# Sequence block with SSM, convolution, layer norm and top-two mixture of experts

A Trainium2 kernel in Tile, and a series of changes to it. Each change is traced through the code, then its result is given.

The kernel runs a state-space branch and a 31-tap convolution branch, projects them, normalises the tokens and routes each token to two of 32 experts. The router ranks the experts by token count, and each entry of `GROUPS` packs the tokens of one to four ranks into the 128 rows of one tile, with anything above the packed capacity left to a loop under `tc.If(most > 0)`. For each group GPSIMD gathers token rows into `gx`, TensorE transposes them into `xt`, `up` accumulates into `gu` in PSUM, `act` applies the gated activation and `down` feeds `ob`, which is scattered to `y_dram`. Weights come in six parts per member through `ring`, a list of `NRING` tiles that `ring_load` overwrites in rotation. Tracked reads and writes of each tile order the engines, and a pool slot passes to its next tile only when every access to the earlier tile is done.

## The inputs

The reference program's inputs, by name, type and shape:

~~~text
x: float32 [1, 512, 2048]
p: float32 [1, 1, 512, 256]
w_in: float32 [1, 2048, 3072]
b_in: float32 [1, 3072]
lam_re: float32 [1, 64, 64]
lam_im: float32 [1, 64, 64]
log_dt: float32 [1, 64]
ssm_b_re: float32 [1, 64, 64, 16]
ssm_b_im: float32 [1, 64, 64, 16]
ssm_c_re: float32 [1, 64, 16, 64]
ssm_c_im: float32 [1, 64, 16, 64]
ssm_d: float32 [1, 1024]
w_glu: float32 [1, 1024, 1024]
b_glu: float32 [1, 1024]
w_dw: float32 [1, 31, 1024]
b_dw: float32 [1, 1024]
conv_ln_g: float32 [1, 1024]
conv_ln_b: float32 [1, 1024]
w_o: float32 [1, 2048, 2048]
b_o: float32 [1, 2048]
ln1_g: float32 [1, 2048]
ln1_b: float32 [1, 2048]
w_rg: float32 [1, 2048, 4]
b_rg: float32 [1, 4]
w_re: float32 [1, 2048, 32]
b_re: float32 [1, 32]
w_gate: float32 [1, 32, 2048, 256]
w_up: float32 [1, 32, 2048, 256]
w_down: float32 [1, 32, 256, 2048]
ln2_g: float32 [1, 2048]
ln2_b: float32 [1, 2048]
w_p: float32 [1, 256, 2048]
w_pg: float32 [1, 2048, 2048]
b_pg: float32 [1, 2048]
ln3_g: float32 [1, 2048]
ln3_b: float32 [1, 2048]
~~~

## The kernel

This version passes the check below. Parts that the changes do not touch are left out, as marked.

~~~python
import math
from contextlib import ExitStack
import concourse.bass as bass
import concourse.tile as tile
from concourse import mybir
from concourse.masks import make_identity
FT = mybir.dt.float32
FR = mybir.dt.float32r
I32 = mybir.dt.int32
AF = mybir.ActivationFunctionType
OP = mybir.AluOpType
AX = mybir.AxisListType
PSUM = bass.MemoryType.PSUM
DRAM = bass.MemoryType.DRAM
P = 128
D = 2048
S = 512
KD = D // P
NB = 8
NN = S // NB
NG = 64
CH = 16
GT = 8
NT = S // P
NE = 32
FH = 256
ALPHA = 2.0 ** 0.25
EPS = 1e-5
GELU = 2.0 * math.sqrt(2.0 / math.pi)
MAGIC = 12582912.0
# ... lines 31 to 36 left out
BIG = 1.0e30
FIXED = (3, 23, 2, 11)
GROUPS = [(32, [(28, 1), (29, 1), (30, 1), (31, 1)]), (128, [(0, 4)]), (32, [(2, 3), (14, 1)]), (128, [(1, 4)]),
          (32, [(3, 3), (15, 1)]), (64, [(5, 2), (6, 2)]), (32, [(4, 3), (13, 1)]), (64, [(7, 2), (8, 2)]),
          (64, [(9, 2), (10, 2)]), (64, [(11, 2), (12, 2)]), (32, [(16, 1), (17, 1), (18, 1), (19, 1)]),
          (32, [(20, 1), (21, 1), (22, 1), (23, 1)]), (32, [(24, 1), (25, 1), (26, 1), (27, 1)])]
NGR = len(GROUPS)
NM = max(len(m) for _, m in GROUPS)
NP = NM * NGR
NRING = 17
NOV = 4
def build(tc, I, out, dbg=None, stages=9):
    nc = tc.nc
    V = nc.vector
    A = nc.scalar
    G = nc.gpsimd
    T = nc.tensor
    dbg = dbg or {}
    top = ExitStack()
    cpool = top.enter_context(tc.tile_pool(reuse_waits="tile", name="cpool", bufs=1))
    rpool = top.enter_context(tc.tile_pool(reuse_waits="tile", name="rpool", bufs=1))
    dpool = top.enter_context(tc.tile_pool(reuse_waits="tile", name="dpool", bufs=1, space=DRAM))
    def dump(name, ap, sel=None):
        if name in dbg:
            nc.sync.dma_start(dbg[name] if sel is None else sel(dbg[name]), ap)
    turn = [0]
    def raw_load(src):
        t = rpool.tile([P, 2048], FT, name="raw", tag="raw", bufs=2)
        nc.sync.dma_start(t, src)
        return t
    def split(hi, lo, src, eng=V):
        A.copy(hi, src)
        eng.tensor_tensor(lo, src, hi.bitcast(FT), op=OP.subtract)
    def hsplit(pool, src, bufs, eng=V):
        hi = pool.tile([P, 1024], FR, name="whi", tag="whi", bufs=bufs)
        lo = pool.tile([P, 1024], FR, name="wlo", tag="wlo", bufs=bufs)
        split(hi, lo, src, eng)
        return hi, lo
    def wsplit(pool, raw, bufs, engs=(V, V)):
        return [hsplit(pool, raw[:, 1024 * q:1024 * q + 1024], bufs, engs[q]) for q in range(2)]
    def ahead(makers, n):
        made, left = [], list(makers)
        while left or made:
            while left and len(made) < (n if isinstance(n, int) else n[0]):
                made.append(left.pop(0)())
            yield made.pop(0)
    def mm3(ps, lh, ll, rh, rl, start, stop):
        T.matmul(ps, lh, rh, start=start, stop=False)
        T.matmul(ps, lh, rl, start=False, stop=False)
        T.matmul(ps, ll, rh, start=False, stop=stop)
    def const(name, shape, dtype=FT, src=None):
        t = cpool.tile(shape, dtype, name=name)
        if src is not None:
            A.dma_start(t, I[src])
        return t
    class Carve:
        def __init__(self, t):
            self.t, self.n = t, 0
        def tile(self, shape, dtype=FT, name=None, bufs=1):
            n = 1
            for d in shape[1:]:
                n *= d
            v = self.t[:, self.n:self.n + n]
            self.n += n
            if dtype != FT:
                v = v.bitcast(dtype)
            if len(shape) == 3:
                v = v.rearrange("p (a b) -> p a b", b=shape[2])
            elif len(shape) == 4:
                v = v.rearrange("p (a b c) -> p a b c", b=shape[2], c=shape[3])
            elif len(shape) == 5:
                v = v.rearrange("p (a b c d) -> p a b c d", b=shape[2], c=shape[3], d=shape[4])
            return v
    def exp_parts(pool, x, shape, tag):
        def w(nm, dt=FT):
            return pool.tile(shape, dt, name=f"{tag}{nm}")
# ... lines 113 to 125 left out
    def exp_of(pool, dst, x, shape, tag):
        h, s2 = exp_parts(pool, x, shape, tag)
        V.scalar_tensor_tensor(dst, h, 1.0, s2, op0=OP.add, op1=OP.mult)
    def rsqrt(pool, v, tag, n=1):
        def w(nm, dt=FT):
            return pool.tile([P, n], dt, name=f"ln{nm}", tag=f"{tag}{nm}", bufs=2)
# ... lines 132 to 146 left out
    def ln_stats(pool, stats, tag):
        mv = pool.tile([P, 2], FT, name="lnmv", tag=f"{tag}mv", bufs=2)
        V.bn_aggr(mv, stats)
        return mv[:, 0:1], rsqrt(pool, mv[:, 1:2], tag)
    def layer_norm(dst, t, mean, rstd, gain, bias):
        V.scalar_tensor_tensor(t, t, mean, gain, op0=OP.subtract, op1=OP.mult)
        V.scalar_tensor_tensor(dst, t, rstd, bias, op0=OP.mult, op1=OP.add)
    def row(pool, name, tag=None):
        t = pool.tile([P, D], FT, name=name, tag=tag or name)
        A.dma_start(t, I[name].broadcast_to([P, D]))
        return t
    def slot_hot(hot, iof, pos):
        V.tensor_tensor(hot, iof.unsqueeze(1).broadcast_to([P, 2 * NT, P]),
                        pos.unsqueeze(2).broadcast_to([P, 2 * NT, P]), op=OP.is_equal)
    def slot_rows(dst, hot, z, val, lp, n):
        for k in range(2 * NT):
            T.matmul(lp[:, 0:n], hot[:, k], val[:, k], start=k == 0, stop=k == 2 * NT - 1)
        V.tensor_scalar(z, lp[:, 0:n], 0.0, 1.0e6, op0=OP.is_equal, op1=OP.mult)
        V.scalar_tensor_tensor(z, lp[:, 0:n], -1.0, z, op0=OP.add, op1=OP.add)
        V.tensor_copy(dst, z)
    def slot_weights(dst, hot, vw, lw, n):
        for k in range(2 * NT):
            T.matmul(lw[:, 0:n], hot[:, k], vw[:, k], start=k == 0, stop=k == 2 * NT - 1)
        V.tensor_copy(dst, lw[:, 0:n])
    ident = cpool.tile([P, P], FT, name="ident")
    make_identity(nc, ident)
    h_dram = dpool.tile([S, D], FT, name="h_dram")
    p_dram = dpool.tile([NT, 4, P, 512], FT, name="p_dram")
    y_dram = [dpool.tile([2 * S, D // 2], FT, name=f"y_dram{c}") for c in range(2)]
    s12 = cpool.tile([P, 72], FT, name="s12")
    tab = cpool.tile([P, 2 * NP + 1], I32, name="tab")
    sv_dram = dpool.tile([P, 6 * NT], FT, name="sv_dram")
    ov_dram = dpool.tile([P, NOV, 3 * NP], I32, name="ov_dram")
    sl0 = cpool.tile([P, 2 * NGR], I32, name="sl0")
    wt0 = cpool.tile([P, NGR], FT, name="wt0")
    z_dram = [dpool.tile([P, S], FT, name=f"z_dram{j}") for j in range(8)]
    c_dram = [dpool.tile([P, S], FT, name=f"c_dram{j}") for j in range(8)]
    wstk = top.enter_context(ExitStack())
    wA = wstk.enter_context(tc.tile_pool(reuse_waits="tile", name="wA", bufs=1, side="right"))
    cstk = top.enter_context(ExitStack())
    cvp = cstk.enter_context(tc.tile_pool(reuse_waits="tile", name="cvp", bufs=1, side="right"))
    hcs = []
    def conv_taps(ct, acc=None):
        spill = acc is None
        if spill:
            acc = cvp.tile([P, S], FT, name="acc", bufs=2)
        hc = hcs[ct]
        V.tensor_scalar(acc, hc[:, 0:S], wdw[:, ct, 0:1], bdw[:, ct:ct + 1], op0=OP.mult, op1=OP.add)
        for k in range(1, 31):
            V.scalar_tensor_tensor(acc, hc[:, k:k + S], wdw[:, ct, k:k + 1], acc, op0=OP.mult, op1=OP.add)
        if spill:
            nc.sync.dma_start(c_dram[ct], acc)
    psA_ = ExitStack()
    psA = psA_.enter_context(tc.tile_pool(reuse_waits="tile", name="psA", bufs=1, space=PSUM))
    bturn = {"ops": 0, "htp": 0}
    def bank(name, bufs=1):
        if name in bturn:
            n = bturn[name]
            bturn[name] += 1
            name, bufs = (("zp", 4) if n % 5 < 4 else ("xp", 1)) if name == "ops" else (("wps", "kps")[n % 2], 1)
        return psA.tile([P, 512], FT, name=name, tag=name, bufs=bufs)
    if True:
        with ExitStack() as s2:
            xpool = s2.enter_context(tc.tile_pool(reuse_waits="tile", name="xpool", bufs=1))
            vstk = ExitStack()
            tpool = vstk.enter_context(tc.tile_pool(reuse_waits="tile", name="tpool", bufs=1))
            xh = xpool.tile([P, KD, S], FR, name="xh")
            xl = xpool.tile([P, KD, S], FR, name="xl")
            def load_x(c):
                r = raw_load(I["xT"][c])
                rv = r.rearrange("p (k t) -> p k t", k=4)
                split(xh[:, 4 * c:4 * c + 4, :], xl[:, 4 * c:4 * c + 4, :], rv)
# ... lines 219 to 226 left out
            b_in = cvp.tile([P, 24], FT, name="b_in")
            A.dma_start(b_in, I["b_in"])
            dsk = tpool.tile([P, 8], FT, name="dsk")
            A.dma_start(dsk, I["ssm_d"])
            wdw = cvp.tile([P, 8, 31], FT, name="wdw")
            A.dma_start(wdw, I["w_dw"])
            bdw = cvp.tile([P, 8], FT, name="bdw")
            A.dma_start(bdw, I["b_dw"])
            sig = tpool.tile([P, 1], FT, name="sig")
            V.memset(sig[0:64], 1.0)
            V.memset(sig[64:128], -1.0)
            one = tpool.tile([P, 1], FT, name="one")
            V.memset(one, 1.0)
            hpi = tpool.tile([P, 1], FT, name="hpi")
            V.memset(hpi, math.pi / 2)
            setup = ExitStack()
            spool = setup.enter_context(tc.tile_pool(reuse_waits="tile", name="spool", bufs=1))
            def st(name, n=1, pool=None):
                return (pool or spool).tile([P, n, NG], FT, name=name)
# ... lines 246 to 258 left out
            ang = spool.tile([P, 7, NG], FT, name="ang")
# ... lines 260 to 272 left out
            ka = spool.tile([P, 7, NG], FT, name="ka")
# ... lines 274 to 278 left out
            sn = spool.tile([P, 7, NG], FT, name="sn")
            cs = spool.tile([P, 7, NG], FT, name="cs")
# ... lines 281 to 288 left out
            Lr = tpool.tile([P, NG, 9], FT, name="Lr")
            Li = tpool.tile([P, NG, 9], FT, name="Li")
# ... lines 291 to 315 left out
            tl = spool.tile([P, NG, 4], FT, name="tl")
# ... lines 317 to 329 left out
            Cb = tpool.tile([P, 8, 4, 6], FT, name="Cb")
            Sb = tpool.tile([P, 8, 4, 6], FT, name="Sb")
# ... lines 332 to 337 left out
            vpool = vstk.enter_context(tc.tile_pool(reuse_waits="tile", name="vpool", bufs=2))
            E = G
            def ssm_tables(ft):
                g0 = GT * ft
                gs = slice(g0, g0 + GT)
                ba, bb, ca, cb = (vpool.tile([P, GT, CH], FT, name=n, bufs=1) for n in ("ba", "bb", "ca", "cb"))
# ... lines 344 to 349 left out
                bw = tpool.tile([P, GT, 2 * CH], FT, name="bw")
                sm = tpool.tile([P, GT, CH], FT, name="sm")
# ... lines 352 to 359 left out
                big = tpool.tile([P, GT, CH, NB], FT, name="big")
                def table(dst, x, y, ts):
                    sh = [P, GT, CH, NB]
                    lr = Lr[:, gs, ts].unsqueeze(2).broadcast_to(sh)
                    li = Li[:, gs, ts].unsqueeze(2).broadcast_to(sh)
                    E.tensor_tensor(dst, lr, x.unsqueeze(3).broadcast_to(sh), op=OP.mult)
                    E.tensor_tensor(big, li, y.unsqueeze(3).broadcast_to(sh), op=OP.mult)
                    E.tensor_tensor(dst, dst, big, op=OP.subtract)
                wt = tpool.tile([P, GT, CH, NB], FT, name="wt")
                table(wt, bw[:, :, 0:CH], bw[:, :, CH:], slice(7, None, -1))
                t1 = vpool.tile([P, GT, CH, NB], FT, name="t1", bufs=2)
                table(t1, ca, cb, slice(1, 9))
                wx = vpool.tile([P, GT, P], FT, name="wx", bufs=1)
# ... lines 373 to 383 left out
                kpad = tpool.tile([P, 2, 7 * CH + P], FT, name="kpad")
                G.memset(kpad[:, :, 0:7 * CH], 0.0)
                A.copy(kpad[:, :, 7 * CH:], kp[:, 0:2 * P].rearrange("p (c n) -> p c n", c=2))
                kd = dpool.tile([GT, CH, 7 * CH + P], FT, name=f"kd{ft}")
                for j in range(4):
                    A.dma_start(kd.rearrange("(c j) h n -> j h c n", c=2)[j], kpad[32 * j:32 * j + CH])
                mr = tpool.tile([P, GT, P], FT, name="mr")
# ... lines 391 to 393 left out
                mt = vpool.tile([P, GT, P], FT, name="mt", bufs=2)
                A.copy(mt.rearrange("p g (h i) -> p g i h", i=NB), mr.rearrange("p g (i h) -> p g i h", i=NB))
                pc = vpool.tile([P, GT, NN], FT, name="pc", bufs=2)
                pz = vpool.tile([P, GT, NN], FT, name="pz", bufs=2)
                cc = tpool.tile([P, 4, NN], FT, name="cc")
                ss = tpool.tile([P, 4, NN], FT, name="ss")
                tm = tpool.tile([P, 4, NN // 2], FT, name="tm")
# ... lines 401 to 420 left out
                co = vpool.tile([P, GT, NN], FT, name="co", bufs=2)
# ... lines 422 to 424 left out
            def flat(t):
                return t.rearrange("p g n -> p (g n)")
            def ssm_tile(ft, u, tabs):
                wx, t1, mt, pc, pz, co = tabs
                ud = dpool.tile([GT, P, NN], FT, name=f"ud{ft}")
                A.dma_start(ud.rearrange("g (h i) n -> (g h) (i n)", i=NB), u)
                ut = vpool.tile([P, GT, NN], FT, name="ut", bufs=2)
                A.dma_start(ut, ud.rearrange("g q n -> q g n"))
                xp = bank("xp")
                def x_mm(g):
                    T.matmul(xp[:, g * NN:(g + 1) * NN], wx[:, g], ut[:, g], start=True, stop=True)
                    if g == GT - 1:
                        scan()
                def scan():
                    xs = vpool.tile([P, S], FT, name="xs", bufs=2)
                    A.copy(xs[0:64], xp[64:128])
                    A.copy(xs[64:128], xp[0:64])
                    xr = vpool.tile([P, S], FT, name="xr", bufs=1)
# ... lines 443 to 445 left out
                    sc = vpool.tile([P, S], FT, name="sc", bufs=1)
# ... lines 447 to 454 left out
                def y_mm(yp, sc, g):
                    o = g * NN
                    T.matmul(yp[:, o:o + NN], mt[:, g], ut[:, g], start=True, stop=False)
                    T.matmul(yp[:, o + 1:o + NN], t1[:, g].rearrange("p h t -> p (h t)"),
                             sc[:, o:o + NN - 1], start=False, stop=True)
                    if g == GT - 1:
                        activate(yp)
                def activate(yp):
                    yb = vpool.tile([P, GT, NN], FT, name="yb", tag="xr", bufs=1)
                    A.copy(flat(yb), yp)
                    yd = dpool.tile([GT, P, NN], FT, name=f"yd{ft}")
                    A.dma_start(yd.rearrange("g q n -> q g n"), yb)
                    yc = vpool.tile([P, S], FT, name="yc", bufs=1)
# ... lines 468 to 470 left out
                    gl = vpool.tile([P, S], FT, name="gl", tag="xs", bufs=2)
# ... lines 472 to 478 left out
            def conv_gate(ct, pv, pg):
                sg = cvp.tile([P, S], FT, name="sg", bufs=1)
                A.activation(sg, pg, AF.Sigmoid, bias=b_in[:, 16 + ct:17 + ct])
                hc = cvp.tile([P, 30 + S], FT, name="hc", bufs=3)
                G.memset(hc[:, 0:30], 0.0)
                V.scalar_tensor_tensor(hc[:, 30:].rearrange("p (n i) -> p i n", i=NB),
                                       pv.rearrange("p (i n) -> p i n", i=NB), b_in[:, 8 + ct:9 + ct],
                                       sg.rearrange("p (i n) -> p i n", i=NB), op0=OP.add, op1=OP.mult)
                return hc
            slot = [0]
            waiting = []
            def later(n, fns):
                waiting.extend((slot[0] + n, fn) for fn in fns)
            def w_in_mm(hl):
                ps = bank("zp", 4)
                for k in range(KD):
                    wh, wl = hl[k // 8]
                    sl = slice(k % 8 * P, (k % 8 + 1) * P)
                    mm3(ps, wh[:, sl], wl[:, sl], xh[:, k], xl[:, k], k == 0, k == KD - 1)
                    if waiting and waiting[0][0] <= slot[0]:
                        waiting.pop(0)[1]()
                return ps
            gates = {}
            tabs = {}
            for s_, f in enumerate(order):
                slot[0] = s_
                if s_ == 22:
# ... lines 506 to 508 left out
                    lp_ = lstk.enter_context(tc.tile_pool(reuse_waits="tile", name="lnp", bufs=1, side="right"))
                    gstk = ExitStack()
                    gp_ = gstk.enter_context(tc.tile_pool(reuse_waits="tile", name="gp", bufs=1, side="right"))
                    hcv = lp_.tile([P, 8, S], FT, name="hcv")
                    zraw = gp_.tile([P, 8, S], FT, name="zraw")
                    zh = gp_.tile([P, 8, S], FR, name="zh")
                    zl = gp_.tile([P, 8, S], FR, name="zl")
# ... lines 516 to 524 left out
                if kind == 0:
                    u = vpool.tile([P, S], FT, name="u", bufs=3)
# ... lines 527 to 539 left out
    if True:
        y2 = s1.enter_context(tc.tile_pool(reuse_waits="tile", name="y2", bufs=1))
        yhl = [[y2.tile([P, KD, 2 * P], FR, name=f"y{a}{g}") for a in "hl"] for g in range(2)]
        def split_tokens(k, src):
            for g in range(2):
                split(yhl[g][0][:, k], yhl[g][1][:, k], src[:, g * 2 * P:(g + 1) * 2 * P], V)
        conv_taps(7, hcv[:, 7])
        lng = lp_.tile([P, 8], FT, name="lng")
        A.dma_start(lng, I["conv_ln_g"])
        lnb = lp_.tile([P, 8], FT, name="lnb")
        A.dma_start(lnb, I["conv_ln_b"])
        bgl = lp_.tile([P, 8], FT, name="bgl")
        A.dma_start(bgl, I["b_glu"])
        onesd = lp_.tile([P, P], FT, name="onesd")
        G.memset(onesd, 1.0 / 768)
        ones1 = lp_.tile([P, P], FT, name="ones1")
        G.memset(ones1, 1.0)
        onec = lp_.tile([P, 1], FT, name="onec")
        G.memset(onec, 1.0 / 1024)
        near = lp_.tile([P, S], FT, name="near")
# ... lines 560 to 565 left out
        sqs = lp_.tile([P, S], FT, name="sqs")
        for k in range(8):
            E_ = V if k == 7 else G
            E_.tensor_tensor(hcv[:, k], hcv[:, k], near, op=OP.subtract)
            sq = sqs if k == 0 else lp_.tile([P, S], FT, name="sq", tag="csg", bufs=2)
# ... lines 571 to 579 left out
        d4, v4 = lp_.tile([P, NT], FT, name="d4"), lp_.tile([P, NT], FT, name="v4")
# ... lines 581 to 587 left out
        for x, n in ((rs4, "sqs"), (d4, "near")):
            t = lp_.tile(sh, FT, name="diag", tag=n)
# ... lines 590 to 594 left out
        sh_ = lp_.tile([P, S], FT, name="sh_")
        A.copy(sh_, ps)
        for q in range(4):
            hl = next(w_in)
            for f in range(2):
# ... lines 600 to 605 left out
                sg = lp_.tile([P, S], FT, name="gsg", tag="ycv", bufs=2)
# ... lines 607 to 611 left out
        def o_mm(ps, m, q, hl):
            ms = slice(m % 2 * P, (m % 2 + 1) * P)
            for kk in range(4):
                wh, wl = hl[kk // 2]
                wv = slice(kk % 2 * 512, kk % 2 * 512 + 512)
                k = 4 * q + kk
                mm3(ps, yhl[m // 2][0][:, k, ms], yhl[m // 2][1][:, k, ms], wh[:, wv], wl[:, wv], k == 0, k == KD - 1)
# ... lines 619 to 624 left out
        wB = s1.enter_context(tc.tile_pool(reuse_waits="tile", name="wB", bufs=1))
        with ExitStack() as s3:
            pp = s3.enter_context(tc.tile_pool(reuse_waits="tile", name="pp", bufs=1))
            r = pp.tile([P, 1796], FT, name="wgb")
# ... lines 629 to 640 left out
        for k in range(8):
# ... lines 642 to 644 left out
            sg = lp_.tile([P, S], FT, name="csg", bufs=2)
            A.activation(sg, hk, AF.Sigmoid, scale=lng[:, k:k + 1], bias=lnb[:, k:k + 1])
            A.activation(hk, hk, AF.Identity, scale=lng[:, k:k + 1], bias=lnb[:, k:k + 1])
            yc = lp_.tile([P, S], FT, name="ycv", bufs=2)
# ... lines 649 to 655 left out
        tp_ = top.enter_context(tc.tile_pool(reuse_waits="tile", name="tp_", bufs=1, side="right"))
        tt = [tp_.tile([P, D], FT, name=f"tt{m}") for m in range(NT)]
        wC = s1.enter_context(tc.tile_pool(reuse_waits="tile", name="wC", bufs=1))
        with ExitStack() as s3:
            w_o = ahead([lambda c=c, q=q: wsplit(wC if q % 2 else wB, raw_load(I["w_o"][c, q]), 4) for c in range(4) for q in range(0 if c else 2, 4)], 3)
            op_ = s3.enter_context(tc.tile_pool(reuse_waits="tile", name="op", bufs=1, side="right"))
            for m in range(NT):
                nc.sync.dma_start(tt[m], I["x_tok"][m])
            st1 = [op_.tile([P, 4, 6], FT, name=f"st{m}") for m in range(NT)]
            wr = op_.tile([P, KD, 36], FT, name="wr")
            A.dma_start(wr, I["w_r"])
            lg = op_.tile([P, NT, 36], FT, name="lg")
            l1T = op_.tile([P, 32], FT, name="l1T")
            A.dma_start(l1T, I["ln1_T"])
            G.tensor_tensor(wr, wr, l1T[:, 0:KD].unsqueeze(2).broadcast_to([P, KD, 36]), op=OP.mult)
            lacc = [op_.tile([P, 36], FT, name=f"la{m}") for m in range(NT)]
            ones = op_.tile([P, P], FT, name="ones")
            G.memset(ones, 1.0)
            iof = op_.tile([P, P], FT, name="iof")
            tri = op_.tile([P, P], FT, name="tri")
            scr = op_.tile([P, D], FT, name="scr")
            ibx = scr[:, 0:512]
            iot = ibx[:, 0:P].bitcast(I32)
            iop = op_.tile([P, NT], I32, name="iop")
            tokv = op_.tile([P, 2, NT, 2], FT, name="tokv")
            ecol = op_.tile([P, 1], FT, name="ecol")
            kb = op_.tile([P, NE], FT, name="kb")
            kbc = op_.tile([NE, 1], FT, name="kbc")
# ... lines 684 to 699 left out
            ptr = rpool.tile([P, 2048], FT, name="raw", tag="raw", bufs=2)
            nc.sync.dma_start(ptr[:, 0:1024], I["pT"])
            pth, ptl = hsplit(wB, ptr[:, 0:1024], 4)
            for q in range(2):
                hl = wsplit(wC, raw_load(I["w_p"][q]), 4)
                for c in range(2):
                    pe_ = op_.tile([P, NT, 512], FT, name="pe", tag=("ln1_g", "ln1_b")[c])
# ... lines 707 to 731 left out
            def finish(m):
                mean, rstd = ln_stats(op_, st1[m], "s")
                nm = op_.tile([P, 1], FT, name="nm", bufs=2)
                V.scalar_tensor_tensor(nm, mean, -1.0, rstd, op0=OP.mult, op1=OP.mult)
                lt = op_.tile([P, 36], FT, name="lt", bufs=2)
# ... lines 737 to 749 left out
            for c in range(4):
                cs_ = slice(c * 512, (c + 1) * 512)
                if c == 2:
                    g1, b1 = (op_.tile([P, D], FT, name=n) for n in ("ln1_g", "ln1_b"))
# ... lines 754 to 760 left out
                def evac(m):
                    V.tensor_tensor(tt[m][:, cs_], ps[m], tt[m][:, cs_], op=OP.add)
                    V.bn_stats(st1[m][:, c], tt[m][:, cs_])
                    logits(m, c)
# ... lines 765 to 779 left out
            rp1 = Carve(op_.tile([P, D], FT, name="rsc1", tag="ln1_g"))
            def rt(name, *shape):
                return rp.tile([P, *shape], FT, name=name)
# ... lines 783 to 791 left out
            V.tensor_tensor(gd, gl, gmb, op=OP.subtract)
            exp_of(rp, ge, gd, [P, NT, 4], "eg")
            V.tensor_reduce(gsum, ge, axis=AX.X, op=OP.add)
            V.reciprocal(gprob, gsum)
            def first_max(mx, x, n, tag, oh=None):
                oh, mn = rt(tag + "oh", NT, n) if oh is None else oh, rt(tag + "mn", NT)
                V.tensor_tensor(oh, x, mx.unsqueeze(2).broadcast_to([P, NT, n]), op=OP.is_equal)
                V.scalar_tensor_tensor(oh, oh, -1000.0, iof[:, 0:n].unsqueeze(1).broadcast_to([P, NT, n]), op0=OP.mult, op1=OP.add)
                V.tensor_reduce(mn, oh, axis=AX.X, op=OP.min)
                V.tensor_tensor(oh, oh, mn.unsqueeze(2).broadcast_to([P, NT, n]), op=OP.is_equal)
                return oh
            gsel = first_max(gmax, gl, 4, "g")
            V.tensor_scalar(pen, gsel, -1.0, BIG, op0=OP.add, op1=OP.mult)
            em = rt("em", NT, NE)
            V.tensor_tensor(em.rearrange("p t (g e) -> p t g e", g=4), el.rearrange("p t (g e) -> p t g e", g=4),
                            pen.unsqueeze(3).broadcast_to([P, NT, 4, 8]), op=OP.add)
            v0, v1 = rt("v0", NT), rt("v1", NT)
            V.tensor_reduce(v0, em, axis=AX.X, op=OP.max)
            oo = rt("oo", 2, NT, NE)
            oh0 = first_max(v0, em, NE, "a", oo[:, 0])
            V.scalar_tensor_tensor(em, oh0, -2.0 * BIG, em, op0=OP.mult, op1=OP.add)
            V.tensor_reduce(v1, em, axis=AX.X, op=OP.max)
            oh1 = first_max(v1, em, NE, "b", oo[:, 1])
            oh = rt("oh", NT, NE)
            V.tensor_tensor(oh, oh0, oh1, op=OP.add)
            cn, cc = bank("ops"), bank("ops")
            for j in range(NT):
                T.matmul(cc[0:NE, 0:1], oh[:, j], ones[:, 0:1], start=j == 0, stop=j == NT - 1)
            for j in range(NT):
                T.matmul(cn[:, 0:NE], ones, oh[:, j], start=j == 0, stop=j == NT - 1)
            rk = bank("yp")
            T.matmul(rk[:, 0:NT * NE], tri, oh.rearrange("p t e -> p (t e)"), start=True, stop=False)
            for j in range(1, NT):
                T.matmul(rk[:, j * NE:NT * NE], ones, oh[:, 0:NT - j].rearrange("p t e -> p (t e)"), start=False, stop=j == NT - 1)
            rkv = rk[:, 0:NT * NE].rearrange("p (t e) -> p t e", t=NT)
            E32 = slice(0, NE)
            ccol, kcol, rcol, krow = rt("ccol", 1)[E32], rt("kcol", 1)[E32], rt("rcol", 1)[E32], rt("krow", NE)[E32]
            gt, om = rt("gt", NE)[E32], rt("om", 3, NP)[E32]
            V.tensor_copy(ccol, cc[E32, 0:1])
            V.scalar_tensor_tensor(kcol, ccol, float(NE), kbc, op0=OP.mult, op1=OP.add)
            V.scalar_tensor_tensor(krow, cn[E32, 0:NE], float(NE), kb[E32], op0=OP.mult, op1=OP.add)
            V.tensor_scalar(gt, krow, kcol, None, op0=OP.is_lt)
            rr, rc = bank("ops"), bank("ops")
            T.matmul(rr[:, 0:NE], ones[E32], gt, start=True, stop=True)
            T.matmul(rc[E32, 0:1], gt, ones[E32, 0:1], start=True, stop=True)
            sv = rt("sv", 3, 2 * NT)
            over, rtok, wts = sv[:, 0], sv[:, 1], sv[:, 2].rearrange("p (j t) -> p j t", j=2)
            pos, gpos = rt("pos", 2 * NT), rt("gpos", 2 * NT)
            pt = rp.tile([P, 2, NT, NE], FT)
            pt2 = pt.rearrange("p j t e -> p (j t) e")
            e2 = [P, 2, NT, NE]
            V.tensor_tensor(pt, oo, rkv.unsqueeze(1).broadcast_to(e2), op=OP.mult)
            V.tensor_reduce(pos, pt2, axis=AX.X, op=OP.add)
            V.tensor_tensor(pt, oo, rr[:, 0:NE].unsqueeze(1).unsqueeze(1).broadcast_to(e2), op=OP.mult)
            V.tensor_reduce(rtok, pt2, axis=AX.X, op=OP.add)
            by_place, pw = rp1.tile([P, 2 * NT, NP], FT), rp.tile([P, 2 * NT, NP], FT)
            pb = [P, 2 * NT, NP]
            V.tensor_tensor(by_place, rank.unsqueeze(1).broadcast_to(pb), rtok.unsqueeze(2).broadcast_to(pb), op=OP.is_equal)
            for dst, n in ((gpos, 1), (over, 2)):
                V.tensor_tensor(pw, by_place, place[:, n].unsqueeze(1).broadcast_to(pb), op=OP.mult)
                V.tensor_reduce(dst, pw, axis=AX.X, op=OP.add)
            V.tensor_tensor(over, pos, over, op=OP.subtract)
            V.tensor_tensor(gpos, gpos, pos, op=OP.add)
            V.tensor_scalar(pos, over, 0.0, 1.0e4, op0=OP.is_ge, op1=OP.mult)
            V.tensor_tensor(gpos, gpos, pos, op=OP.add)
            hot = rp1.tile([P, 2 * NT, P], FT)
            slot_hot(hot, iof, gpos)
            ing = rp1.tile([P, 2 * NT, NGR], FT)
            V.tensor_reduce(ing, by_place.rearrange("p n (m g) -> p n g m", m=NM), axis=AX.X, op=OP.add)
            v4 = [P, 2 * NT, 2, NGR]
            val, vw = rp1.tile(v4, FT), rp1.tile([P, 2 * NT, NGR], FT)
            V.tensor_tensor(val, ing.unsqueeze(2).broadcast_to(v4),
                            tokv.rearrange("p j t a -> p (j t) a").unsqueeze(3).broadcast_to(v4), op=OP.mult)
            slot_rows(sl0, hot, rp1.tile([P, 2 * NGR], FT), val.rearrange("p n a g -> p n (a g)"), bank("htp"), 2 * NGR)
            V.tensor_tensor(v1, v1, v0, op=OP.subtract)
            ex = rt("ex", NT)
            exp_of(rp, ex, v1, [P, NT], "et")
            V.tensor_scalar(v0, ex, 1.0, None, op0=OP.add)
            V.reciprocal(v0, v0)
            V.tensor_tensor(wts[:, 0], v0, gprob, op=OP.mult)
            V.tensor_tensor(wts[:, 1], wts[:, 0], ex, op=OP.mult)
            V.tensor_tensor(vw, ing, sv[:, 2].unsqueeze(2).broadcast_to([P, 2 * NT, NGR]), op=OP.mult)
            slot_weights(wt0, hot, vw, bank("htp"), NGR)
            od = bank("ops")
            V.tensor_copy(rcol, rc[E32, 0:1])
            V.tensor_scalar(om[:, 2], rank[E32], rcol, None, op0=OP.is_equal)
            for j, w in enumerate((ecol[E32], ccol)):
                V.tensor_scalar(om[:, j], om[:, 2], w, None, op0=OP.mult)
            T.matmul(od[:, 0:2 * NP], ones[E32], om[:, 0:2].rearrange("p a e -> p (a e)"), start=True, stop=True)
            gcn, cmax = rt("gcn", NP), rt("cmax", 1)
            V.tensor_copy(tab[:, 0:NP], od[:, 0:NP])
            V.tensor_tensor(gcn, od[:, NP:2 * NP], place[:, 2], op=OP.subtract)
            V.tensor_scalar(gcn, gcn, 0.0, None, op0=OP.max)
            V.tensor_reduce(cmax, gcn, axis=AX.X, op=OP.max)
            V.tensor_copy(tab[:, NP:2 * NP], gcn)
            V.tensor_copy(tab[:, 2 * NP:], cmax)
            A.dma_start(sv_dram, sv.rearrange("p a n -> p (a n)"))
            dump("sl0", sl0); dump("wts", wts)
    psA_.close()
    s1.close()
    s5 = top.enter_context(ExitStack())
    if True:
        psE = s5.enter_context(tc.tile_pool(reuse_waits="tile", name="psE", bufs=1, space=PSUM))
        ep = s5.enter_context(tc.tile_pool(reuse_waits="tile", name="ep", bufs=1))
        def bank(name, bufs=1):
            return psE.tile([P, 512], FT, name=name, tag=name, bufs=bufs)
        def big(name):
            return ep.tile([P, D], FT, name=name)
        ring = [rpool.tile([P, D], FT, name="raw", tag="raw", bufs=2) for _ in range(2)] + [big(f"ring{n}") for n in range(2, NRING)]
        xt = ep.tile([P, KD, P], FT, name="xt")
        gx, ob = big("gx"), big("ob")
        turn = [0]
        def ring_load(src):
            t = ring[turn[0] % NRING]
            turn[0] += 1
            nc.sync.dma_start(t, src)
            return t
        def gather(ig):
            G.indirect_dma_start(out=gx, out_offset=None, in_=h_dram,
                                 in_offset=bass.IndirectOffsetOnAxis(ap=ig, axis=0), bounds_check=S - 1, oob_is_err=False)
        def scatter(isc, q):
            G.indirect_dma_start(out=y_dram[q], out_offset=bass.IndirectOffsetOnAxis(ap=isc, axis=0),
                                 in_=ob[:, q * 1024:(q + 1) * 1024], in_offset=None,
                                 bounds_check=2 * S - 1, oob_is_err=False)
        def columns():
            for q in range(4):
                ps = bank("xtp")
                for kk in range(4):
                    k = 4 * q + kk
                    T.transpose(ps[:, kk * P:(kk + 1) * P], gx[:, k * P:(k + 1) * P], ident)
                o = xt[:, 4 * q:4 * q + 4].rearrange("p k t -> p (k t)")
                if q % 2:
                    A.copy(o, ps)
                else:
                    V.tensor_copy(o, ps)
        def strips(width, members):
            r, at = [], 0
            for j, (_, u) in enumerate(members):
                r += [(j, slice(c, c + width)) for c in range(at, at + 32 * u, width)]
                at += 32 * u
            return r
        def up(gu, st, raws, q):
            for kk in range(4):
                k = 4 * q + kk
                for j, cols in st:
                    T.matmul(gu[cols], xt[:, k, cols], raws[j][:, kk * 512:(kk + 1) * 512], start=k == 0, stop=k == KD - 1)
        def act(gu, w):
            act = ep.tile([P, FH], FT, name="act")
            at = ep.tile([P, 2, P], FT, name="at", bufs=2)
            A.activation(act, gu[:, 0:FH], AF.Sigmoid)
            V.tensor_tensor(act, act, gu[:, 0:FH], op=OP.mult)
            V.scalar_tensor_tensor(act, act, w, gu[:, FH:], op0=OP.mult, op1=OP.mult)
            ps = bank("atp")
            for k in range(2):
                T.transpose(ps[:, k * P:(k + 1) * P], act[:, k * P:(k + 1) * P], ident)
            A.copy(at.rearrange("p k t -> p (k t)"), ps[:, 0:2 * P])
            return at
        def down(at, st, raws, q, isc):
            outs = [bank("dps", 4) for _ in range(2)]
            for c in range(2):
                for k in range(2):
                    o = k * 1024 + c * 512
                    for j, cols in st:
                        T.matmul(outs[c][cols], at[:, k, cols], raws[j][:, o:o + 512], start=k == 0, stop=k == 1)
            for c in range(2):
                (A.copy if c else V.tensor_copy)(ob[:, q * 1024 + c * 512:q * 1024 + (c + 1) * 512], outs[c])
            scatter(isc, q)
        G.memset(gx, 0.0)
        ids = {}
        ids_ = ep.tile([P, NP], I32, name="ids")
        def expert(i, j):
            if i == 0:
                return slice(FIXED[j], FIXED[j] + 1)
            if (i, j) not in ids:
                r = j * NGR + i
                ids[i, j] = nc.values_load(ids_[0:1, r:r + 1], engines=[mybir.EngineType.SP], min_val=0, max_val=NE - 1)
            return bass.ds(ids[i, j], 1)
        def part(e, q):
            src = I["w_gu"][e, q] if q < 4 else I["w_dn"][e, q - 4]
            return src.rearrange("e p n -> p (e n)")
        def loads(i, q):
            return [ring_load(part(expert(i, j), q)) for j in range(len(GROUPS[i][1]))]
        early = [loads(0, q) for q in range(NRING // 4)]
        for m in range(NT):
            A.mul(tt[m], tt[m], ALPHA)
        gather(sl0[:, 0:1])
        V.tensor_copy(ids_, tab[:, 0:NP])
        columns()
        for i, (width, members) in enumerate(GROUPS):
            st = strips(width, members)
            gu = bank("gu", 2)
            if i + 1 < NGR and i:
                gather(sl0[:, i + 1:i + 2])
            for q in range(4):
                up(gu, st, early[q] if i == 0 and q < len(early) else loads(i, q), q)
            at = act(gu, wt0[:, i:i + 1])
            if i + 1 < NGR and i:
                columns()
            for q in range(2):
                down(at, st, loads(i, 4 + q), q, sl0[:, NGR + i:NGR + i + 1])
            if i:
                continue
            most = nc.values_load(tab[0:1, 2 * NP:], min_val=0, max_val=S)
            with tc.If(most > 0):
                cv, cg = Carve(ob), Carve(gx)
                sv, place = cv.tile([P, 3, 2 * NT]), cv.tile([P, NP])
                pb, v4 = [P, 2 * NT, NP], [P, 2 * NT, 2, NP]
                nc.sync.dma_start(sv.rearrange("p a n -> p (a n)"), sv_dram)
                nc.sync.dma_start(place, I["place"][0:1].broadcast_to([P, NP]))
                iot, iof, z = cv.tile([P, P], I32), cv.tile([P, P]), cv.tile([P, 2 * NP])
                tokv, slx = cv.tile([P, 2, NT, 2]), cv.tile([P, NOV, 3 * NP], I32)
                hot = cg.tile([P, 2 * NT, P])
                by_place, vw, val = cv.tile(pb), cv.tile(pb), cg.tile(v4)
# ... lines 1005 to 1008 left out
                for j in range(2):
                    V.tensor_copy(tokv[:, j, :, 0], iop)
                    V.tensor_scalar(tokv[:, j, :, 1], tokv[:, j, :, 0], 2.0, float(j - 1), op0=OP.mult, op1=OP.add)
                V.tensor_tensor(by_place, place.unsqueeze(1).broadcast_to(pb), sv[:, 1].unsqueeze(2).broadcast_to(pb), op=OP.is_equal)
                V.tensor_tensor(val, by_place.unsqueeze(2).broadcast_to(v4),
                                tokv.rearrange("p j t a -> p (j t) a").unsqueeze(3).broadcast_to(v4), op=OP.mult)
                V.tensor_tensor(vw, by_place, sv[:, 2].unsqueeze(2).broadcast_to(pb), op=OP.mult)
                for c in range(NOV):
                    slot_hot(hot, iof, sv[:, 0])
                    slot_rows(slx[:, c, 0:2 * NP], hot, z, val.rearrange("p n a e -> p n (a e)"), bank("gu", 2), 2 * NP)
                    slot_weights(slx[:, c, 2 * NP:].bitcast(FT), hot, vw, bank("gu", 2), NP)
                    V.tensor_scalar(sv[:, 0], sv[:, 0], -float(P), None, op0=OP.add)
                nc.sync.dma_start(ov_dram, slx)
                V.memset(gx, 0.0)
                with tc.For_i(0, NP, 1) as n:
                    mine = nc.values_load(tab[0:1, bass.ds(n + NP, 1)], min_val=0, max_val=S)
                    with tc.If(mine > 0):
                        e = bass.ds(nc.values_load(tab[0:1, bass.ds(n, 1)], min_val=0, max_val=NE - 1), 1)
                        for c in range(NOV):
                            with tc.If(mine > c * P):
                                so = ep.tile([P, 3], I32, name="so")
                                for a in range(3):
                                    nc.sync.dma_start(so[:, a:a + 1], ov_dram[:, c, bass.ds(n + a * NP, 1)])
                                gather(so[:, 0:1])
                                columns()
                                def chunk(q):
                                    nc.sync.dma_start(gx, part(e, q))
                                    return [gx]
                                whole = [(0, slice(0, P))]
                                gu = bank("gu", 2)
                                for q in range(4):
                                    up(gu, whole, chunk(q), q)
                                at = act(gu, so[:, 2:3].bitcast(FT))
                                for q in range(2):
                                    down(at, whole, chunk(4 + q), q, so[:, 1:2])
                                V.memset(gx, 0.0)
            gather(sl0[:, 1:2])
            columns()
    s5.close()
    with ExitStack() as s5:
        psF = s5.enter_context(tc.tile_pool(reuse_waits="tile", name="psF", bufs=1, space=PSUM))
        def bank(name, bufs=1):
            return psF.tile([P, 512], FT, name=name, tag=name, bufs=bufs)
        fh = s5.enter_context(tc.tile_pool(reuse_waits="tile", name="fh", bufs=1))
        h2 = tt
        g2, b2 = (fh.tile([P, D], FT, name=n) for n in ("g2", "b2"))
        fpws = [fh.tile([P, 512], FT, name=f"fpw{j}") for j in range(2)]
        fsgs = [fh.tile([P, 512], FT, name=f"fsg{j}") for j in range(2)]
        bpgs = [fh.tile([P, 512], FT, name=f"bpg{j}") for j in range(2)]
        st3 = fh.tile([P, NT, 4, 6], FT, name="st3")
        wF = s5.enter_context(tc.tile_pool(reuse_waits="tile", name="wF", bufs=1))
        fystk = ExitStack()
        fy = fystk.enter_context(tc.tile_pool(reuse_waits="tile", name="fy", bufs=1))
# ... lines 1062 to 1067 left out
        raws = [rpool.tile([P, D], FT, name="raw", tag="raw", bufs=2) for _ in range(2)] + [fy.tile([P, D], FT, name=f"fr{n}") for n in range(2)]
        for q in range(3):
            nc.sync.dma_start(raws[q], I["w_pg"][0, q])
        y0 = [fy.tile([P, 2, 1024], FT, name=f"y0{c}") for c in range(2)]
# ... lines 1072 to 1077 left out
        def load_y(r, m, c):
            for q in range(2):
                nc.sync.dma_start(r[:, :, q * 512:(q + 1) * 512], yv[c][m, :, :, q * 512:(q + 1) * 512])
# ... lines 1081 to 1085 left out
        def f_mm(ps, m, q, hl):
            ms = slice(m * P, (m + 1) * P)
            for kk in range(4):
                wh, wl = hl[kk // 2]
                wv = slice(kk % 2 * 512, kk % 2 * 512 + 512)
                k = 4 * q + kk
                mm3(ps, h2h[:, k, ms], h2l[:, k, ms], wh[:, wv], wl[:, wv], k == 0, k == KD - 1)
        def gate(m, c, ps, bpg):
            cs_ = slice(c * 512, (c + 1) * 512)
            flip[0] ^= 1
            o, sg = fpws[flip[0]], fsgs[flip[0]]
            nc.sync.dma_start(o, p_dram[m, c])
            V.tensor_tensor(sg, ps, bpg, op=OP.add)
            A.activation(sg, sg, AF.Sigmoid)
            V.tensor_tensor(sg, o, sg, op=OP.mult)
            V.scalar_tensor_tensor(h2[m][:, cs_], h2[m][:, cs_], ALPHA, sg, op0=OP.mult, op1=OP.add)
            V.bn_stats(st3[:, m, c], h2[m][:, cs_])
        def after(x, v):
            t = fh.tile([P, 1], FT, name="mean", bufs=2)
            V.scalar_tensor_tensor(t, x, 0.0, v, op0=OP.mult, op1=OP.add)
            return t
        def total(m):
            t = h2[m]
            st2 = fh.tile([P, 4, 6], FT, name="st2", bufs=2)
            if m:
                rs = [rpool.tile([P, 2, 1024], FT, name="raw", tag="raw", bufs=2) for _ in range(2)]
# ... lines 1112 to 1141 left out
        fp = s5.enter_context(tc.tile_pool(reuse_waits="tile", name="fp", bufs=1))
        h2h = fp.tile([P, KD, S], FR, name="h2h")
        h2l = fp.tile([P, KD, S], FR, name="h2l")
# ... lines 1145 to 1185 left out
def prep(inp):
# ... lines 1187 to 1190 left out
    C = np.ascontiguousarray
# ... lines 1192 to 1230 left out
def kernel(**inputs):
# ... lines 1232 to 1236 left out
    ins = {k: nc.dram_tensor(k, a.shape, mybir.dt.from_np(a.dtype), kind="ExternalInput").ap() for k, a in arrays.items()}
    out = nc.dram_tensor("out", (S, D), FT, kind="ExternalOutput").ap()
# ... lines 1239 to 1244 left out
~~~

## The check

Each version is built for the chip and then run in the instruction-level simulator with its race detector on. The run must end, and the outputs must be finite and agree with the reference within bounds. A version can fail by a data race (a PSUM bank conflict among them), a semaphore race, a deadlock, NaN or inf, wrong values, a read of memory that it has not written, or a refusal by the build. The simulator fills memory that was never written with NaN and refuses most reads of bytes that still belong to an earlier tile. Tile gives a tile its slot at its first write; tiles of one tag take their slots in the order in which the code first writes them, while other ready work may be reordered; a deadlock over slots is found when the kernel is built.

## Change 1, to the kernel above

~~~diff
--- before.py
+++ after.py
@@ -971,7 +971,7 @@
             return src.rearrange("e p n -> p (e n)")
         def loads(i, q):
             return [ring_load(part(expert(i, j), q)) for j in range(len(GROUPS[i][1]))]
-        early = [loads(0, q) for q in range(NRING // 4)]
+        early = [loads(0, q) for q in range(6)]
         for m in range(NT):
             A.mul(tt[m], tt[m], ALPHA)
         gather(sl0[:, 0:1])
@@ -983,12 +983,12 @@
             if i + 1 < NGR and i:
                 gather(sl0[:, i + 1:i + 2])
             for q in range(4):
-                up(gu, st, early[q] if i == 0 and q < len(early) else loads(i, q), q)
+                up(gu, st, loads(i, q) if i else early[q], q)
             at = act(gu, wt0[:, i:i + 1])
             if i + 1 < NGR and i:
                 columns()
             for q in range(2):
-                down(at, st, loads(i, 4 + q), q, sl0[:, NGR + i:NGR + i + 1])
+                down(at, st, loads(i, 4 + q) if i else early[4 + q], q, sl0[:, NGR + i:NGR + i + 1])
             if i:
                 continue
             most = nc.values_load(tab[0:1, 2 * NP:], min_val=0, max_val=S)
~~~

The change loads all six parts of the first group's weights into `early` before the group loop, and both `up` and `down` of that group take their weights from it. Two things are to be checked: whether each `ring` tile still holds the part that `early` names when `up` or `down` reads it, and whether `early[4 + q]` holds the `w_dn` parts that `down` expects.

`GROUPS[0]` has four members, so each `loads(0, q)` makes four `ring_load` calls and six parts make 24. The tile is `ring[turn[0] % NRING]` with `NRING` 17: calls 0 to 16 fill tiles 0 to 16, and calls 17 to 23 write tiles 0 to 6 again. All 24 stand before the group loop, so no `up` reads in between. `early[0]` names tiles 0 to 3 and `early[1]` tiles 4 to 7. Each matmul is ordered after the latest earlier write of its tile, so no race arises, and in tiles 0 to 6 `up` reads what calls 17 to 23 left.

`part` gives `I["w_dn"][e, q - 4]` from q 4 on, so calls 16 to 23 are the `w_dn` parts: `early[4]` in tiles 16, 0, 1, 2 and `early[5]` in 3 to 6. At i 0 no further `loads` runs, and `down` gets its parts.

`up` does not: for q 0 all four members, and for q 1 members 0 to 2, multiply `xt` by `w_dn` values. `gu` is finite and wrong, and so are the rows that `scatter` writes.

Verdict: it gives wrong values.

Result: the version gave wrong values.

~~~text
output 0 (1, 512, 2048): relative error 4.240e-02 (under 2e-2 is asked for); farthest at (0, 368, 1570): -576.7725830078125 for 8.839679718017578
~~~

## Change 2, to the kernel above

This one passes the check and is taken as given; a later change starts from it.

~~~diff
--- before.py
+++ after.py
@@ -35,11 +35,11 @@
 PI2B = 1.9350051879882812e-3
 PI2C = 2.0 * math.pi - PI2A - PI2B
 BIG = 1.0e30
-FIXED = (3, 23, 2, 11)
-GROUPS = [(32, [(28, 1), (29, 1), (30, 1), (31, 1)]), (128, [(0, 4)]), (32, [(2, 3), (14, 1)]), (128, [(1, 4)]),
-          (32, [(3, 3), (15, 1)]), (64, [(5, 2), (6, 2)]), (32, [(4, 3), (13, 1)]), (64, [(7, 2), (8, 2)]),
-          (64, [(9, 2), (10, 2)]), (64, [(11, 2), (12, 2)]), (32, [(16, 1), (17, 1), (18, 1), (19, 1)]),
-          (32, [(20, 1), (21, 1), (22, 1), (23, 1)]), (32, [(24, 1), (25, 1), (26, 1), (27, 1)])]
+FIXED = (0, NE - 1)
+GROUPS = [(64, [(30, 2), (31, 2)]), (128, [(0, 4)]), (32, [(2, 3), (13, 1)]), (128, [(1, 4)]),
+          (32, [(3, 3), (14, 1)]), (64, [(5, 2), (6, 2)]), (32, [(4, 3), (15, 1)]), (64, [(7, 2), (8, 2)]),
+          (32, [(9, 2), (11, 1), (12, 1)]), (32, [(10, 2), (16, 1), (17, 1)]), (32, [(18, 1), (19, 1), (20, 1), (21, 1)]),
+          (32, [(22, 1), (23, 1), (24, 1), (25, 1)]), (32, [(26, 1), (27, 1), (28, 1), (29, 1)])]
 NGR = len(GROUPS)
 NM = max(len(m) for _, m in GROUPS)
 NP = NM * NGR
@@ -971,7 +971,7 @@
             return src.rearrange("e p n -> p (e n)")
         def loads(i, q):
             return [ring_load(part(expert(i, j), q)) for j in range(len(GROUPS[i][1]))]
-        early = [loads(0, q) for q in range(NRING // 4)]
+        early = [loads(0, q) for q in range(6)]
         for m in range(NT):
             A.mul(tt[m], tt[m], ALPHA)
         gather(sl0[:, 0:1])
@@ -983,7 +983,7 @@
             if i + 1 < NGR and i:
                 gather(sl0[:, i + 1:i + 2])
             for q in range(4):
-                up(gu, st, early[q] if i == 0 and q < len(early) else loads(i, q), q)
+                up(gu, st, loads(i, q) if i else early[q], q)
             at = act(gu, wt0[:, i:i + 1])
             if i + 1 < NGR and i:
                 columns()
~~~

## Change 3, on top of change 2

~~~diff
--- before.py
+++ after.py
@@ -988,7 +988,7 @@
             if i + 1 < NGR and i:
                 columns()
             for q in range(2):
-                down(at, st, loads(i, 4 + q), q, sl0[:, NGR + i:NGR + i + 1])
+                down(at, st, loads(i, 4 + q) if i else early[4 + q], q, sl0[:, NGR + i:NGR + i + 1])
             if i:
                 continue
             most = nc.values_load(tab[0:1, 2 * NP:], min_val=0, max_val=S)
~~~

The change makes `down` of the first group take its weights from `early[4 + q]` instead of loading them again. Two things are to be checked: whether `early[4]` and `early[5]` hold the two `w_dn` parts of each member in the order `down` indexes them, and whether no later `ring_load` reaches their `ring` tiles before `down` has read them.

In the version it starts from, `GROUPS[0]` has two members and `early` covers q 0 to 5. `loads(0, 4)` fetches `part(e, 4)`, which is `I["w_dn"][e, 0]`, for member 0 and then member 1; `loads(0, 5)` fetches `I["w_dn"][e, 1]` in the same order. `down` walks `for j, cols in st:` and takes `raws[j]`, where `j` is the member number from `strips`. For q 0 and 1, `early[4 + q]` is therefore the list that `loads(0, 4 + q)` builds, with the same experts, half and order.

The twelve early `ring_load` calls occupy tiles 0 to 11 of 17, `early[4]` in 8 and 9 and `early[5]` in 10 and 11. At i 0 both conditional expressions pick `early` and call nothing, and the overflow block loads into `gx`. Group 1, with one member, makes calls 12 to 17 on tiles 12 to 16 and 0. Tile 8 returns at call 25, in group 2. That DMA follows `down` of group 0 in the program, and the tracked write-after-read makes it wait for those matmuls.

Verdict: it passes the check.

Result: the version passed the check.

## Change 4, on top of change 3

~~~diff
--- before.py
+++ after.py
@@ -844,7 +844,7 @@
             V.tensor_reduce(pos, pt2, axis=AX.X, op=OP.add)
             V.tensor_tensor(pt, oo, rr[:, 0:NE].unsqueeze(1).unsqueeze(1).broadcast_to(e2), op=OP.mult)
             V.tensor_reduce(rtok, pt2, axis=AX.X, op=OP.add)
-            by_place, pw = rp1.tile([P, 2 * NT, NP], FT), rp.tile([P, 2 * NT, NP], FT)
+            by_place, pw = rp1.tile([P, 2 * NT, NP], FT), rp1.tile([P, 2 * NT, NP], FT)
             pb = [P, 2 * NT, NP]
             V.tensor_tensor(by_place, rank.unsqueeze(1).broadcast_to(pb), rtok.unsqueeze(2).broadcast_to(pb), op=OP.is_equal)
             for dst, n in ((gpos, 1), (over, 2)):
@@ -854,7 +854,7 @@
             V.tensor_tensor(gpos, gpos, pos, op=OP.add)
             V.tensor_scalar(pos, over, 0.0, 1.0e4, op0=OP.is_ge, op1=OP.mult)
             V.tensor_tensor(gpos, gpos, pos, op=OP.add)
-            hot = rp1.tile([P, 2 * NT, P], FT)
+            hot = op_.tile([P, 2 * NT, P], FT, name="hot", tag="ln1_g")
             slot_hot(hot, iof, gpos)
             ing = rp1.tile([P, 2 * NT, NGR], FT)
             V.tensor_reduce(ing, by_place.rearrange("p n (m g) -> p n g m", m=NM), axis=AX.X, op=OP.add)
~~~

The change carves `pw` from `rp1` instead of `rp` and makes `hot` a tile of its own in `op_` under tag `ln1_g`. Two things are to be checked: whether the pieces carved from `rp1` fit in the 2048 columns of `rsc1`, and whether every access to `rsc1` can finish before the first write of `hot` needs the slot of `ln1_g`.

With `NP` 52 and `NGR` 13, `by_place` and `pw` take 8 × 52 = 416 columns each, `ing` and `vw` 104 each, `val` 208 and the scratch of `slot_rows` 26. That is 1274 of the 2048 columns of `rsc1`. Against the version it starts from, 1024 columns of `hot` leave and 416 of `pw` enter, so the pieces fit.

`op_` has `bufs=1`, so tag `ln1_g` owns one slot, and `rsc1` holds it. `hot` now has the same tag, and its first write, the `is_equal` in `slot_hot`, needs that slot. The slot is freed once every access to `rsc1` has finished. Among these is `T.matmul(lp[:, 0:n], hot[:, k], val[:, k], start=k == 0, stop=k == 2 * NT - 1)`, because `val` is carved from `rp1`. That matmul reads `hot`, which is unwritten. The write of `hot` waits for `rsc1`, `rsc1` waits for the matmul, and the matmul waits for the write.

Behind the circle `sl0` never arrives, so `gather`, `up` and `down` stall. The two `raw` tiles in `ring` keep both slots, and the final stage's load into `raws[q]` also stands still.

Verdict: it deadlocks.

Result: the version deadlocked.

~~~text
DeadlockException: Deadlock detected!
Tile raw_8501 (needed by I-8505, InstDMACopy from kernel.py::1070) is waiting for a slot of tag 'raw' (without tag= or offset=, a tile's tag is its name) of pool 'rpool' (bufs=2); all of that tag's slots are held by raw_5819, raw_5820.
Tile hot_5748 (needed by I-5749, InstTensorTensor from kernel.py::159) is waiting for a slot of tag 'ln1_g' of pool 'op' (bufs=1); all of that tag's slots are held by rsc1_5673.
If the tiles on a line above must be live at the same time, raise bufs= for their tag or give some of them another tag.
  line 1239, in kernel: with tile.TileContext(nc, schedule_with_timeline_sim=True) as tc:
~~~

## Change 5, on top of change 3

~~~diff
--- before.py
+++ after.py
@@ -43,7 +43,8 @@
 NGR = len(GROUPS)
 NM = max(len(m) for _, m in GROUPS)
 NP = NM * NGR
-NRING = 17
+NRING = 10
+NPAIR = 12
 NOV = 4
 def build(tc, I, out, dbg=None, stages=9):
     nc = tc.nc
~~~

The change lowers `NRING` from 17 to 10 and adds a constant `NPAIR`, which no shown line uses. Two things are to be checked: whether the `ring` tiles named in `early` still hold the first group's parts when `up` and `down` read them, and whether the four-member groups read each `ring` tile before `ring_load` comes round to it again.

In the version it starts from, `early` makes 6 × 2 = 12 `ring_load` calls before the group loop. `ring` now has ten tiles, two tagged `raw` and `ring2` to `ring9`, and the index is `turn[0] % NRING`. Calls 0 to 9 fill tiles 0 to 9, and calls 10 and 11, which are `loads(0, 5)`, write tiles 0 and 1 again. `early[0]` names those two tiles, and no `up` has run. Each matmul is ordered after the latest earlier write, so `up` with q 0 reads `I["w_dn"][e, 1]` of both members where `I["w_gu"][e, 0]` belongs. Contraction steps k 0 to 3 of `gu` use the wrong weights. `early[1]` to `early[5]` keep their parts, so `down` still reads its own.

A four-member group calls `ring_load` four times and then hands the list to one `up` or `down`. A tile comes round ten calls later, after that read in the program, and the tracked write-after-read holds the DMA back. That place holds.

The first group alone is damaged: its `gu` is finite but wrong, and `scatter` writes wrong rows.

Verdict: it gives wrong values.

Result: the version gave wrong values.

~~~text
output 0 (1, 512, 2048): relative error 1.894e-01 (under 2e-2 is asked for); farthest at (0, 255, 1557): 508.3688049316406 for -422.0030517578125
~~~

## Change 6, to the kernel above

~~~diff
--- before.py
+++ after.py
@@ -971,7 +971,7 @@
             return src.rearrange("e p n -> p (e n)")
         def loads(i, q):
             return [ring_load(part(expert(i, j), q)) for j in range(len(GROUPS[i][1]))]
-        early = [loads(0, q) for q in range(NRING // 4)]
+        early = [loads(0, q) for q in range(3)]
         for m in range(NT):
             A.mul(tt[m], tt[m], ALPHA)
         gather(sl0[:, 0:1])
@@ -983,7 +983,7 @@
             if i + 1 < NGR and i:
                 gather(sl0[:, i + 1:i + 2])
             for q in range(4):
-                up(gu, st, early[q] if i == 0 and q < len(early) else loads(i, q), q)
+                up(gu, st, early[q] if i == 0 and q < 3 else loads(i, q), q)
             at = act(gu, wt0[:, i:i + 1])
             if i + 1 < NGR and i:
                 columns()
~~~

The change loads three parts per member of the first group's weights into `early` instead of `NRING // 4`, and the loop loads the fourth just before its `up`. Two things are to be checked: whether each of the four `up` calls of that group receives its own quarter, and whether the `ring` tiles that `loads(0, 3)` writes hold no part still to be read.

`GROUPS[0]` has four members, so `early` makes 12 `ring_load` calls: `early[0]` in tiles 0 to 3, `early[1]` in 4 to 7, `early[2]` in 8 to 11. In the loop `early[q] if i == 0 and q < 3 else loads(i, q)` takes these for q 0, 1 and 2. At q 3 it evaluates `loads(0, 3)`, whose `part(e, 3)` is `I["w_gu"][e, 3]` for members 0 to 3 in order. `up` with q covers k from 4q to 4q + 3, so each call receives the quarter of its own k range. Later groups have i above 0 and always load.

`loads(0, 3)` makes calls 12 to 15. With `NRING` 17 these are tiles 12 to 15, which no earlier call of this rotation wrote, so no part of `early` is touched. The two `down` loads then make calls 16 to 23, on tiles 16 and 0 to 6. Tiles 0 to 6 held `early[0]` and three parts of `early[1]`, which `up` reads earlier in the program. The tracked write-after-read makes each DMA wait for those matmuls, so every part is read before it is replaced.

Verdict: it passes the check.

Result: the version passed the check.

## Change 7, on top of change 6

~~~diff
--- before.py
+++ after.py
@@ -36,9 +36,9 @@
 PI2C = 2.0 * math.pi - PI2A - PI2B
 BIG = 1.0e30
 FIXED = (3, 23, 2, 11)
-GROUPS = [(32, [(28, 1), (29, 1), (30, 1), (31, 1)]), (128, [(0, 4)]), (32, [(2, 3), (14, 1)]), (128, [(1, 4)]),
-          (32, [(3, 3), (15, 1)]), (64, [(5, 2), (6, 2)]), (32, [(4, 3), (13, 1)]), (64, [(7, 2), (8, 2)]),
-          (64, [(9, 2), (10, 2)]), (64, [(11, 2), (12, 2)]), (32, [(16, 1), (17, 1), (18, 1), (19, 1)]),
+GROUPS = [(32, [(28, 1), (29, 1), (30, 1), (31, 1)]), (128, [(0, 4)]), (32, [(2, 3), (11, 1)]), (128, [(1, 4)]),
+          (32, [(3, 3), (12, 1)]), (64, [(5, 2), (6, 2)]), (32, [(4, 3), (13, 1)]), (64, [(7, 2), (8, 2)]),
+          (64, [(9, 2), (10, 2)]), (32, [(14, 1), (15, 1)]), (32, [(16, 1), (17, 1), (18, 1), (19, 1)]),
           (32, [(20, 1), (21, 1), (22, 1), (23, 1)]), (32, [(24, 1), (25, 1), (26, 1), (27, 1)])]
 NGR = len(GROUPS)
 NM = max(len(m) for _, m in GROUPS)
@@ -971,7 +971,7 @@
             return src.rearrange("e p n -> p (e n)")
         def loads(i, q):
             return [ring_load(part(expert(i, j), q)) for j in range(len(GROUPS[i][1]))]
-        early = [loads(0, q) for q in range(3)]
+        early = [loads(0, q) for q in range(6)]
         for m in range(NT):
             A.mul(tt[m], tt[m], ALPHA)
         gather(sl0[:, 0:1])
~~~

The change regroups the ranks in `GROUPS`, leaving one group with two one-unit members, and extends `early` to six parts while `up` still takes three from it. Two things are to be checked: whether every row of `gu` and `outs[c]` that is read has been written by that group's matmuls, and whether each `ring` tile in `early` keeps its part until `up` reads it.

Group 9 is now `(32, [(14, 1), (15, 1)])`. `strips` gives `slice(0, 32)` for member 0 and `slice(32, 64)` for member 1, so `up` writes `gu[cols]` on rows 0 to 63 only. `A.activation(act, gu[:, 0:FH], AF.Sigmoid)` then reads all 128 rows. `gu` has two banks, both used by earlier groups, and the Trainium skill's page "PSUM — Partial Sum Buffer" says that a starting matmul clears bits, not data, and only over the quadrants it writes. Rows 64 to 127 still belong to an earlier `gu`, and the simulator refuses the read. A chip would return the old sums there.

`early` now makes 24 `ring_load` calls on 17 tiles. Calls 17 to 23 overwrite tiles 0 to 6, which are `early[0]` and three parts of `early[1]`, before `up` reads them. This second fault would give wrong values on a chip too. It spoils group 0 with finite numbers that are compared only after the run ends, so the refused read in group 9 stops the run first.

Verdict: it reads memory that it has not written, or goes out of bounds.

Result: the version read memory that it had not written, or went out of bounds.

~~~text
RuntimeError: Attempt to read data for psum tensor gu_7683 (id: 292) accessed memory that's potentially conflicting with
  - gu_7421 (line 897, 
~~~
